# Pre-normalising x by its RMS before the transposes, with the prologue of the ACT, DVE and PE streams reordered to match

A Trainium2 kernel in raw Bass, reviewed for correctness before it was run.

## The reference

~~~python
import math
import jax
import jax.numpy as jnp
from jax import lax
import numpy as np
D_MODEL = 2048
BATCH = 1
SEQ = 256
DEPTH = 1
CHUNK = 64
NORM_EPS = 1e-6
RWKV_HEAD_DIM = 64
RWKV_HEADS = D_MODEL // RWKV_HEAD_DIM
RWKV_DECAY_LORA = 96
RWKV_AAA_LORA = 96
RWKV_GATE_LORA = 256
RWKV_GN_EPS = 64e-5
GDN_HEAD_DIM = 128
GDN_HEADS = D_MODEL // GDN_HEAD_DIM
GDN_CONV = 4
D_FF = -(-8 * D_MODEL // (3 * 256)) * 256
RWKV_SPLITS = (D_MODEL, D_MODEL, D_MODEL, RWKV_DECAY_LORA, RWKV_AAA_LORA, RWKV_GATE_LORA)
RWKV_COLS = sum(RWKV_SPLITS)
IN_SPLITS = (RWKV_COLS, 3 * D_MODEL, D_MODEL, GDN_HEADS, GDN_HEADS, D_MODEL, D_MODEL)
IN_COLS = sum(IN_SPLITS)
kernel_name = 'hybrid_rwkv7_gdn_sandwich_block'
def _split(t, sizes):
    return jnp.split(t, [int(s) for s in np.cumsum(sizes)[:-1]], axis=-1)
def rmsnorm(x, w, eps=NORM_EPS):
    xf = x.astype(jnp.float32)
    y = xf * lax.rsqrt(jnp.mean(xf * xf, axis=-1, keepdims=True) + eps)
    return (y * w.astype(jnp.float32)).astype(x.dtype)
def l2norm(x, eps=1e-6):
    xf = x.astype(jnp.float32)
    return xf * lax.rsqrt(jnp.sum(xf * xf, axis=-1, keepdims=True) + eps)
def token_shift(x):
    return jnp.pad(x, ((0, 0), (1, 0), (0, 0)))[:, :-1]
def causal_depthwise_conv(x, w):
    k_width, chans = w.shape
    return lax.conv_general_dilated(
        x, w[:, None, :].astype(x.dtype), window_strides=(1,),
        padding=[(k_width - 1, 0)], dimension_numbers=('NWC', 'WIO', 'NWC'),
        feature_group_count=chans)
def rwkv7_recurrence(r, w, k, v, a, b):
    bsz, _, heads, n = r.shape
    def step(state, inp):
        r_t, w_t, k_t, v_t, a_t, b_t = inp
        sa = jnp.einsum('bhvk,bhk->bhv', state, a_t)
        state = (state * w_t[:, :, None, :] + sa[..., None] * b_t[:, :, None, :]
                 + v_t[..., None] * k_t[:, :, None, :])
        return state, jnp.einsum('bhvk,bhk->bhv', state, r_t)
    xs = tuple(jnp.moveaxis(t, 1, 0) for t in (r, w, k, v, a, b))
    s0 = jnp.zeros((bsz, heads, n, n), jnp.float32)
    _, y = lax.scan(step, s0, xs)
    return jnp.moveaxis(y, 0, 1)
def gated_delta_rule_chunked(q, k, v, g, beta):
    bsz, seq, heads, dk = q.shape
    dv = v.shape[-1]
    n_chunks = seq // CHUNK
    def blocks(t):
        t = t.reshape((bsz, n_chunks, CHUNK, heads) + t.shape[3:])
        return jnp.moveaxis(t, 3, 1)
    q, k, v, g, beta = blocks(q), blocks(k), blocks(v), blocks(g), blocks(beta)
    gc = jnp.cumsum(g, axis=-1)
    causal = jnp.tril(jnp.ones((CHUNK, CHUNK), bool))
    strict = jnp.tril(jnp.ones((CHUNK, CHUNK), bool), -1)
    decay = jnp.exp(jnp.where(causal, gc[..., :, None] - gc[..., None, :], -jnp.inf))
    kb = k * beta[..., None]
    vb = v * beta[..., None]
    lower = jnp.where(strict, jnp.einsum('bhncd,bhnsd->bhncs', kb, k) * decay, 0.0)
    eye = jnp.eye(CHUNK, dtype=q.dtype)
    tmat = lax.linalg.triangular_solve(eye + lower, jnp.broadcast_to(eye, lower.shape),
                                       left_side=True, lower=True)
    u = tmat @ vb
    wk = tmat @ (kb * jnp.exp(gc)[..., None])
    qk = jnp.einsum('bhncd,bhnsd->bhncs', q, k) * decay
    q_dec = q * jnp.exp(gc)[..., None]
    k_dec = k * jnp.exp(gc[..., -1:] - gc)[..., None]
    g_last = jnp.exp(gc[..., -1])
    def step(state, inp):
        u_i, w_i, qk_i, qd_i, kd_i, gl_i = inp
        v_new = u_i - w_i @ state
        o_i = qd_i @ state + qk_i @ v_new
        state = state * gl_i[..., None, None] + jnp.swapaxes(kd_i, -1, -2) @ v_new
        return state, o_i
    xs = tuple(jnp.moveaxis(t, 2, 0) for t in (u, wk, qk, q_dec, k_dec, g_last))
    s0 = jnp.zeros((bsz, heads, dk, dv), jnp.float32)
    _, o = lax.scan(step, s0, xs)
    o = jnp.moveaxis(o, 0, 2)
    return jnp.moveaxis(o, 1, 3).reshape(bsz, seq, heads, dv)
def hybrid_layer(x, norm_mix_pre, norm_mix_post, norm_ffn_pre, norm_ffn_post, w_in,
                 rwkv_mix, rwkv_w0, rwkv_w2, rwkv_a0, rwkv_a2, rwkv_g2, rwkv_k_k, rwkv_k_a,
                 rwkv_r_k, rwkv_ln_w, rwkv_ln_b, gdn_conv_w, gdn_a_log, gdn_dt_bias,
                 gdn_norm_w, w_out, ffn_w_gate, ffn_w_up, ffn_w_down):
    bsz, seq, d = x.shape
    f32 = jnp.float32
    rwkv_heads = lambda t: t.reshape(bsz, seq, RWKV_HEADS, RWKV_HEAD_DIM)
    gdn_heads = lambda t: t.reshape(bsz, seq, GDN_HEADS, GDN_HEAD_DIM)
    xn = rmsnorm(x, norm_mix_pre)
    p = (xn @ w_in).astype(f32)
    p_rwkv, p_qkv, p_z, p_beta, p_alpha, p_gate_a, p_gate_b = _split(p, IN_SPLITS)
    p_rwkv = p_rwkv + (token_shift(p_rwkv) - p_rwkv) * rwkv_mix.astype(f32)
    r, k, v, lw, la, lg = _split(p_rwkv, RWKV_SPLITS)
    w_log = -jax.nn.softplus(-(rwkv_w0.astype(f32) + jnp.tanh(lw) @ rwkv_w2.astype(f32))) - 0.5
    decay = jnp.exp(-jnp.exp(w_log))
    a = jax.nn.sigmoid(rwkv_a0.astype(f32) + la @ rwkv_a2.astype(f32))
    out_gate = jax.nn.sigmoid(lg) @ rwkv_g2.astype(f32)
    kk = l2norm(rwkv_heads(k * rwkv_k_k.astype(f32)))
    k = k * (1.0 + (a - 1.0) * rwkv_k_a.astype(f32))
    rh, kh, vh, ah = rwkv_heads(r), rwkv_heads(k), rwkv_heads(v), rwkv_heads(a)
    y = rwkv7_recurrence(rh, rwkv_heads(decay), kh, vh, -kk, kk * ah)
    mu = jnp.mean(y, axis=-1, keepdims=True)
    var = jnp.mean(jnp.square(y - mu), axis=-1, keepdims=True)
    y = ((y - mu) * lax.rsqrt(var + RWKV_GN_EPS)).reshape(bsz, seq, d) * rwkv_ln_w.astype(f32) + rwkv_ln_b.astype(f32)
    bonus = jnp.sum(rh * kh * rwkv_r_k.astype(f32), axis=-1, keepdims=True) * vh
    y_a = (y + bonus.reshape(bsz, seq, d)) * out_gate
    qkv = jax.nn.silu(causal_depthwise_conv(p_qkv, gdn_conv_w.astype(f32)))
    q, k, v = _split(qkv, (d, d, d))
    q = l2norm(gdn_heads(q)) * GDN_HEAD_DIM ** -0.5
    k = l2norm(gdn_heads(k))
    beta = jax.nn.sigmoid(p_beta)
    g = -jnp.exp(gdn_a_log.astype(f32)) * jax.nn.softplus(p_alpha + gdn_dt_bias.astype(f32))
    o = gated_delta_rule_chunked(q, k, gdn_heads(v), g, beta)
    o = rmsnorm(o, gdn_norm_w) * jax.nn.silu(gdn_heads(p_z))
    y_b = o.reshape(bsz, seq, d)
    mixed = jax.nn.sigmoid(p_gate_a) * y_a + jax.nn.sigmoid(p_gate_b) * y_b
    x = x + rmsnorm(mixed.astype(x.dtype) @ w_out, norm_mix_post)
    xn = rmsnorm(x, norm_ffn_pre)
    hidden = jax.nn.silu(xn @ ffn_w_gate) * (xn @ ffn_w_up)
    return x + rmsnorm(hidden @ ffn_w_down, norm_ffn_post)
def setup_inputs(seed: int = 0) -> dict:
    key = jax.random.key(seed)
    ks = jax.random.split(key, 26)
    L, D = DEPTH, D_MODEL
    nrm = lambda kk, shape, s: s * jax.random.normal(kk, shape, jnp.float32)
    gain = lambda kk, shape: 1.0 + nrm(kk, shape, 0.05)
    dt = jnp.exp(jax.random.uniform(ks[21], (L, GDN_HEADS), jnp.float32, math.log(1e-3), math.log(1e-1)))
    return {
        'x': nrm(ks[0], (BATCH, SEQ, D), 1.0),
        'norm_mix_pre': gain(ks[1], (L, D)),
        'norm_mix_post': gain(ks[2], (L, D)),
        'norm_ffn_pre': gain(ks[3], (L, D)),
        'norm_ffn_post': gain(ks[4], (L, D)),
        'w_in': nrm(ks[5], (L, D, IN_COLS), D ** -0.5),
        'rwkv_mix': jax.random.uniform(ks[6], (L, RWKV_COLS), jnp.float32),
        'rwkv_w0': jnp.linspace(-5.0, 1.0, D, dtype=jnp.float32)[None, :] + nrm(ks[7], (L, D), 0.1),
        'rwkv_w2': nrm(ks[8], (L, RWKV_DECAY_LORA, D), 0.1 * RWKV_DECAY_LORA ** -0.5),
        'rwkv_a0': nrm(ks[9], (L, D), 0.1),
        'rwkv_a2': nrm(ks[10], (L, RWKV_AAA_LORA, D), 0.1 * RWKV_AAA_LORA ** -0.5),
        'rwkv_g2': nrm(ks[11], (L, RWKV_GATE_LORA, D), RWKV_GATE_LORA ** -0.5),
        'rwkv_k_k': 0.85 + nrm(ks[12], (L, D), 0.05),
        'rwkv_k_a': gain(ks[13], (L, D)),
        'rwkv_r_k': nrm(ks[14], (L, RWKV_HEADS, RWKV_HEAD_DIM), 0.1),
        'rwkv_ln_w': gain(ks[15], (L, D)),
        'rwkv_ln_b': nrm(ks[16], (L, D), 0.02),
        'gdn_conv_w': nrm(ks[17], (L, GDN_CONV, 3 * D), GDN_CONV ** -0.5),
        'gdn_a_log': jnp.log(jax.random.uniform(ks[18], (L, GDN_HEADS), jnp.float32, 1.0, 16.0)),
        'gdn_dt_bias': dt + jnp.log(-jnp.expm1(-dt)),
        'gdn_norm_w': gain(ks[19], (L, GDN_HEAD_DIM)),
        'w_out': nrm(ks[20], (L, D, D), D ** -0.5),
        'ffn_w_gate': nrm(ks[22], (L, D, D_FF), D ** -0.5),
        'ffn_w_up': nrm(ks[23], (L, D, D_FF), D ** -0.5),
        'ffn_w_down': nrm(ks[24], (L, D_FF, D), D_FF ** -0.5),
    }
def reference(x, norm_mix_pre, norm_mix_post, norm_ffn_pre, norm_ffn_post, w_in,
              rwkv_mix, rwkv_w0, rwkv_w2, rwkv_a0, rwkv_a2, rwkv_g2, rwkv_k_k, rwkv_k_a,
              rwkv_r_k, rwkv_ln_w, rwkv_ln_b, gdn_conv_w, gdn_a_log, gdn_dt_bias,
              gdn_norm_w, w_out, ffn_w_gate, ffn_w_up, ffn_w_down):
    h = x
    for l in range(DEPTH):
        h = hybrid_layer(h, norm_mix_pre[l], norm_mix_post[l], norm_ffn_pre[l], norm_ffn_post[l],
                         w_in[l], rwkv_mix[l], rwkv_w0[l], rwkv_w2[l], rwkv_a0[l], rwkv_a2[l],
                         rwkv_g2[l], rwkv_k_k[l], rwkv_k_a[l], rwkv_r_k[l], rwkv_ln_w[l],
                         rwkv_ln_b[l], gdn_conv_w[l], gdn_a_log[l], gdn_dt_bias[l],
                         gdn_norm_w[l], w_out[l], ffn_w_gate[l], ffn_w_up[l], ffn_w_down[l])
    return h
_drawn_inputs = setup_inputs
def setup_inputs(seed=0):
    import zlib
    import numpy as np
    out = dict(_drawn_inputs(seed))
    spreads = {}
    factors = {'rwkv_w2': 8.0, 'rwkv_k_k': 4.411, 'rwkv_ln_b': 5.102}
    for name, (base, spread) in spreads.items():
        noise = np.random.default_rng([zlib.crc32(name.encode()), seed]).standard_normal(out[name].shape)
        drawn = base * np.exp(spread * noise) if base else spread * noise
        out[name] = jnp.asarray(drawn.astype(out[name].dtype))
    for name, factor in factors.items():
        out[name] = (out[name] * factor).astype(out[name].dtype)
    return out
~~~

## The kernel before

This version passed the check below.

Parts that the change does not touch are left out, as marked.

~~~python
from contextlib import ExitStack
import math
import numpy as np
import concourse.bass as bass
from concourse import mybir
F32 = mybir.dt.float32
F32R = mybir.dt.float32r
I32 = mybir.dt.int32
ALU = mybir.AluOpType
ACT = mybir.ActivationFunctionType
AX = mybir.AxisListType
P = 128
D = 2048
T = 256
NT = T // P
KC = D // P
NU = D // P
CH = 64
RH = 64
BK = 32
FF = 5632
FB = FF // 512
FKC = FF // P
LORA_W, LORA_A, LORA_G = 96, 96, 256
COL_LORA = 3 * D
COL_QKV = 3 * D + LORA_W + LORA_A + LORA_G
COL_Z = COL_QKV + 3 * D
COL_BETA = COL_Z + D
COL_GATE = COL_BETA + 32
NORM_EPS = 1e-6
GN_EPS = 64e-5
KAPPA = math.exp(-0.5)
PW = 384
QU = 24
QL = 16
LW = 480
QBUF = 4
LEAD = 2
FIRST = 18
(MIX_R, MIX_K, MIX_V, W0, A0, K_K, K_A, R_K) = range(8)
TAP = (8, 11, 16, 19)
NORM1, NORM2 = 14, 15
OMM, OKA, HW0, HA0 = 22, 25, 26, 27
NPAR = 28
class Steps:
    def __init__(self, sem, names):
        self.sem, self.names, self.n, self.next = sem, list(names), len(names), 0
# ... lines 48 to 54 left out
    def step(self, name, ins):
        ins.then_inc(self.sem, self.at(name))
def rsqrt_names(tag):
    return [f"{tag}{i}" for i in range(11)]
def rsqrt(nc, dve, done, tag, unit, y, v, t, lag=0):
    names = iter(rsqrt_names(tag))
    def step(ins):
        name = next(names)
        done.step(name, ins)
        dve.wait_ge(done.sem, done.after(name, unit, lag))
    step(nc.vector.tensor_scalar(y.bitcast(I32), v.bitcast(I32), -0.5, 1597463007.0, ALU.mult, ALU.add))
    step(nc.vector.tensor_scalar(v, v, -0.5, None, ALU.mult))
    for _ in range(3):
        step(nc.vector.tensor_tensor(t, y, y, ALU.mult))
        step(nc.vector.tensor_tensor(t, t, v, ALU.mult))
        step(nc.vector.scalar_tensor_tensor(y, t, 1.5, y, ALU.add, ALU.mult))
def build(nc, a, out):
    with ExitStack() as ctx:
        def sb(name, shape, dt=F32, c=ctx):
            return c.enter_context(nc.sbuf_tensor(name, shape, dt))
        def sem(name):
            return ctx.enter_context(nc.semaphore(name))
        ps = ctx.enter_context(nc.psum_tensor("ps", [P, 8, 512], F32))
        xh = sb("xh", [P, KC, T], F32R)
        xl = sb("xl", [P, KC, T], F32R)
        ident = sb("ident", [P, P])
        par = sb("par", [P, NPAR, NU])
        par2 = par[:].rearrange("p a b -> p (a b)")
        rx = sb("rx", [P, NT])
        keep = sb("keep", [P, KC, T])
        mixT = keep
        weights_in = [sem(f"weights_in{i}") for i in range(3)]
        small_in = sem("small_in")
        rows_in = sem("rows_in")
        tiles = sem("tiles")
        x_in = [sem(f"x_in{i}") for i in range(2)]
        masks_made = sem("masks_made")
        hi_ready, lo_ready = sem("hi_ready"), sem("lo_ready")
        quantum_done, pass_out = sem("quantum_done"), sem("pass_out")
        front_sem = [sem(f"{e}_front") for e in ("pe", "act", "dve", "pool")]
        back_sem = [sem(f"{e}_back") for e in ("pe", "act", "dve", "pool")]
        lora_in, gate_in, lnw_in, lnb_in = sem("lora_in"), sem("gate_in"), sem("lnw_in"), sem("lnb_in")
        w_in3 = a["w_in"][0].rearrange("(kc p) n -> p kc n", p=P)
        mix_ctx = ctx.enter_context(ExitStack())
        def mb(name, shape, dt=F32):
            return sb(name, shape, dt, mix_ctx)
        raw = [mb(f"raw{i}", [P, 8, PW]) for i in range(3)]
        pu = mb("pu", [P, NT, 3 * PW])
        hi = [mb(f"hi{i}", [P, 2, PW], F32R) for i in range(QBUF)]
        lo = [mb(f"lo{i}", [P, 2, PW], F32R) for i in range(QBUF)]
        tlw = mb("tlw", [LORA_W, T])
        tla = mb("tla", [LORA_A, T])
# ... lines 107 to 123 left out
        def columns(j, u):
# ... lines 125 to 128 left out
            return [COL_Z + u * P, COL_GATE + u * P, COL_GATE + D + u * P]
        def load_unit_weights(sp, u):
            for i in range(6):
                j, half = i // 2, i % 2
                fill = 4 + i
                sp.wait_ge(lo_ready, 24 * u + (4 * fill - 8))
                for seg, col in enumerate(columns(j, u)):
                    sp.dma_start(raw[fill % 3][:, :, seg * P:(seg + 1) * P],
                                 w_in3[:, 8 * half:8 * half + 8, bass.ds(col, P)]
                                 ).then_inc(weights_in[fill % 3], 16)
        def count(u, q):
            return q if u is None else QU * u + (QL + q)
        def raw_quantum(u, q):
            if u is None:
                return raw[(q // 4) % 3][:].rearrange("p a b -> p (a b)")[:, LW * (q % 4):LW * (q % 4) + LW]
            return raw[(q // 4 + 1) % 3][:, 2 * (q % 4):2 * (q % 4) + 2, :]
        def split_of(tiles_, u, q):
            if u is None:
                return tiles_[q % QBUF][:].rearrange("p a b -> p (a b)")[:, 0:LW]
            return tiles_[q % QBUF][:]
        def split_hi(act, u, q):
            fill = q // 4 + (0 if u is None else 4)
            arrived = 48 * (fill // 3 + 1)
            act.wait_ge(weights_in[fill % 3], arrived if u is None else 96 * u + arrived)
            if not (u is None and q < QBUF):
                act.wait_ge(quantum_done, count(u, q + 1 - QBUF))
            nc.scalar.activation(split_of(hi, u, q), raw_quantum(u, q), ACT.Copy).then_inc(hi_ready, 1)
        def split_lo(dve, u, q):
            dve.wait_ge(hi_ready, count(u, q + 1))
            nc.vector.tensor_tensor(split_of(lo, u, q), raw_quantum(u, q),
                                    split_of(hi, u, q).bitcast(F32), ALU.subtract).then_inc(lo_ready, 1)
        def product(o, kc, t, high, low):
            xs = slice(t * P, (t + 1) * P)
            nc.tensor.matmul(o, xh[:, kc, xs], high, start=kc == 0, stop=False)
            nc.tensor.matmul(o, xh[:, kc, xs], low, start=False, stop=False)
            return nc.tensor.matmul(o, xl[:, kc, xs], high, start=False, stop=kc == KC - 1)
        def project(pe, u, q):
            j = q // 8
            if q % 8 == 0 and not (isinstance(u, int) and u + j == 0):
                pe.wait_ge(pass_out, 3 * u + (2 + j))
            pe.wait_ge(lo_ready, count(u, q + 1))
            for k in range(2):
                for t in range(NT):
                    last = product(ps[:, 6 + t, 0:PW], 2 * (q % 8) + k, t, hi[q % QBUF][:, k, :], lo[q % QBUF][:, k, :])
            last.then_inc(quantum_done, 1)
        def project_lora(pe, q):
            pe.wait_ge(lo_ready, count(None, q + 1))
            for t in range(NT):
                last = product(ps[:, 4 + t, 0:LW], q, t, split_of(hi, None, q), split_of(lo, None, q))
            last.then_inc(quantum_done, 1)
        def take_out(act, u, j):
            act.wait_ge(quantum_done, count(u, 8 * (j + 1)))
            for t in range(NT):
                last = nc.scalar.activation(pu[:, t, (j % 3) * PW:(j % 3 + 1) * PW], ps[:, 6 + t, 0:PW], ACT.Copy,
                                            scale=rx[:, t:t + 1])
            last.then_inc(pass_out, 1)
        def pass_columns(u, j):
            return 3 * u + (3 + j)
        G8 = range(KC // 2)
        pre_dve = Steps(sem("pre_dve"), ["par"] + [f"lo{g}" for g in G8] + ["var"] + rsqrt_names("rs")
                        + ["omm", "oka", "hw0", "ha0", "lomm0", "lomm1", "lomm2", "lomm3", "gnw"]
                        + ["shift0", "shift1", "shift2", "shift3", "tlg", "beta", "y", "ymax", "yabs", "sp", "g"])
        pre_act = Steps(sem("pre_act"), [f"hi{g}" for g in G8] + ["ss0", "ss1"]
                        + ["un0", "un1", "un2", "un3", "tlw", "tla", "tlg", "beta", "alog", "exp", "ln"])
        pre_pe = Steps(sem("pre_pe"), ["par"] + [f"x{g}" for g in G8] + ["lora"])
        def transpose_x_pe(pe, done, src, read_out, groups=G8):
            for g in groups:
                if g >= 4:
                    pe.wait_ge(read_out.sem, read_out.after(f"lo{g - 4}"))
                for k in range(2):
                    for t in range(NT):
                        last = nc.tensor.transpose(ps[:, g % 4, k * T + t * P:k * T + (t + 1) * P],
                                                   src[:, t, (2 * g + k) * P:(2 * g + k + 1) * P], ident[:])
                done.step(f"x{g}", last)
        def transpose_x_act(act, done, turned, weight, groups=G8):
            for g in groups:
                act.wait_ge(turned.sem, turned.after(f"x{g}"))
                for k in range(2):
                    kc = 2 * g + k
                    last = nc.scalar.activation(xh[:, kc, :], ps[:, g % 4, k * T:(k + 1) * T], ACT.Copy,
                                                scale=par[:, weight, kc:kc + 1])
                done.step(f"hi{g}", last)
        def transpose_x_dve(dve, done, high, weight, groups=G8):
            for g in groups:
                dve.wait_ge(high.sem, high.after(f"hi{g}"))
                for k in range(2):
                    kc = 2 * g + k
                    last = nc.vector.scalar_tensor_tensor(
                        xl[:, kc, :], ps[:, g % 4, k * T:(k + 1) * T], par[:, weight, kc:kc + 1],
                        xh[:, kc, :].bitcast(F32), ALU.mult, ALU.subtract)
                done.step(f"lo{g}", last)
        w2s = mb("w2s", [LORA_W, P])
        a2s = mb("a2s", [LORA_A, P])
# ... lines 222 to 228 left out
            g2 = a["rwkv_g2"][0].rearrange("(k p) n -> p k n", p=P)
            eng.dma_start(g2s[:], g2[:, :, bass.ds(u * P, P)]).then_inc(gate_in, 16)
        def load_lnw(eng, u):
            eng.dma_start(lnw[:], a["rwkv_ln_w"][0][bass.ds(u * P, P)].partition_broadcast(P)).then_inc(lnw_in, 16)
        def load_lnb(eng, u):
            eng.dma_start(lnb[:], a["rwkv_ln_b"][0][bass.ds(u * P, P)].partition_broadcast(P)).then_inc(lnb_in, 16)
        N_SMALL = 7
        N_ROWS = 14
        with ExitStack() as c1:
            def tb(name, shape, dt=F32):
                return sb(name, shape, dt, c1)
            xt = tb("xt", [P, NT, D])
            junk = tb("junk", [P, D])
            prow = [tb(f"prow{i}", [P, P]) for i in range(3)]
            ss = tb("ss", [P, NT])
            rt = tb("rt", [P, NT])
            lp = tb("lp", [P, NT, 480])
            lmix = tb("lmix", [P, 4])
            lomm = tb("lomm", [P, 4])
            lf = tb("lf", [P, 4, T])
            alog = tb("alog", [P, NU])
            dtb = tb("dtb", [P, NU])
            sp1 = tb("sp1", [P, NT, NU])
            sp2 = tb("sp2", [P, NT, NU])
            wide = tb("wide", [P, P])
            lora_cols = ((0, LORA_W), (LORA_W, LORA_A), (LORA_W + LORA_A, P), (LORA_W + LORA_A + P, P))
            def rows(v):
                return v.rearrange("(u p) -> u p", p=P)
            mix = a["rwkv_mix"][0]
            with nc.Block() as block:
                @block.sync
                def _(sp):
                    x2d = a["x"][0].rearrange("(t p) n -> p t n", p=P)
                    for i in range(2):
                        sp.dma_start(xt[:, :, i * D // 2:(i + 1) * D // 2], x2d[:, :, i * D // 2:(i + 1) * D // 2]
                                     ).then_inc(x_in[i], 16)
                    for fill in range(4):
                        if fill >= 3:
                            sp.wait_ge(lo_ready, 4 * fill - 8)
                        for at, col, n in ((0, COL_LORA, 224), (224, COL_LORA + 224, 224), (448, COL_BETA, 32)):
                            to = raw[fill % 3][:].rearrange("p a b -> p (a b)")[:, 0:4 * LW]
                            sp.dma_start(to.rearrange("p (k n) -> p k n", k=4)[:, :, at:at + n],
                                         w_in3[:, 4 * fill:4 * fill + 4, col:col + n]
                                         ).then_inc(weights_in[fill % 3], 16)
                    load_unit_weights(sp, 0)
                @block.gpsimd
                def _(pool):
                    made = [0]
                    def chain(ins):
                        made[0] += 1
                        ins.then_inc(masks_made, 1)
# ... lines 280 to 320 left out
                    nc.gpsimd.memset(st_eps[:, 0:4], GN_EPS)
                    nc.gpsimd.memset(st_eps[:, 4:6], NORM_EPS)
                @block.scalar
                def _(act):
                    A, D_, Pe = pre_act, pre_dve, pre_pe
                    vecs = [mix[0:D], mix[D:2 * D], mix[2 * D:3 * D], a["rwkv_w0"][0], a["rwkv_a0"][0],
                            a["rwkv_k_k"][0], a["rwkv_k_a"][0], a["rwkv_r_k"][0].rearrange("h n -> (h n)")]
                    act.dma_start(prow[1][96:112, :], rows(a["norm_mix_pre"][0])).then_inc(rows_in, 16)
                    act.dma_start(prow[1][112:128, :], rows(a["norm_ffn_pre"][0])).then_inc(rows_in, 16)
                    conv = a["gdn_conv_w"][0]
                    for i in range(2):
                        act.dma_start(prow[1][48 * i:48 * i + 48, :], rows(conv[i])).then_inc(rows_in, 16)
                        act.dma_start(prow[2][48 * i:48 * i + 48, :], rows(conv[2 + i])).then_inc(rows_in, 16)
                    for i, v in enumerate(vecs):
                        act.dma_start(prow[0][16 * i:16 * i + 16, :], rows(v)).then_inc(rows_in, 16)
                    act.wait_ge(D_.sem, D_.after("par"))
                    transpose_x_act(act, A, Pe, NORM1, range(0, 6))
                    split_hi(act, None, 0)
                    transpose_x_act(act, A, Pe, NORM1, range(6, 7))
                    split_hi(act, None, 1)
                    transpose_x_act(act, A, Pe, NORM1, range(7, 8))
                    for q in (2, 3, 4):
                        split_hi(act, None, q)
                    for t in range(NT):
                        if t:
                            act.wait_ge(A.sem, A.after("ss0"))
                        A.step(f"ss{t}", nc.scalar.activation(junk[:], xt[:, t, :], ACT.Square,
                                                              accum_out=ss[:, t:t + 1]))
                    with nc.allow_non_contiguous_dma(reason="a few hundred single values"):
                        for i, (c0, n) in enumerate(lora_cols):
                            act.dma_start(lmix[0:n, i:i + 1],
                                          mix[3 * D + c0:3 * D + c0 + n].rearrange("(p a) -> p a", a=1)
                                          ).then_inc(small_in, 16)
                    act.dma_start(alog[:], a["gdn_a_log"][0].partition_broadcast(P)).then_inc(small_in, 16)
                    act.dma_start(dtb[:], a["gdn_dt_bias"][0].partition_broadcast(P)).then_inc(small_in, 16)
                    act.dma_start(gnw[:], a["gdn_norm_w"][0].partition_broadcast(P)).then_inc(small_in, 16)
                    for q in range(5, QL):
                        split_hi(act, None, q)
                    load_lora(act, 0)
                    load_gate(act, 0)
                    load_lnw(act, 0)
                    load_lnb(act, 0)
                    for q in range(2):
                        split_hi(act, 0, q)
                    act.wait_ge(quantum_done, QL)
                    act.wait_ge(D_.sem, D_.after("rs10"))
                    for t in range(NT):
                        nc.scalar.activation(lp[:, t, :], ps[:, 4 + t, 0:LW], ACT.Copy,
                                             scale=rx[:, t:t + 1]).then_inc(pass_out, 1)
                    for q in range(2, 6):
                        split_hi(act, 0, q)
                    act.wait_ge(Pe.sem, Pe.after("lora"))
                    act.wait_ge(D_.sem, D_.after("lomm3"))
                    for i, (_, n) in enumerate(lora_cols):
                        A.step(f"un{i}", nc.scalar.activation(
                            lf[0:n, i, :], ps[0:n, i // 2, (i % 2) * T:(i % 2 + 1) * T], ACT.Copy,
                            scale=lomm[0:n, i:i + 1]))
                    split_hi(act, 0, 6)
                    act.wait_ge(D_.sem, D_.after("shift3"))
                    A.step("tlw", nc.scalar.activation(tlw[:], lf[0:LORA_W, 0, :], ACT.Tanh))
                    A.step("tla", nc.scalar.activation(tla[:], lf[0:LORA_A, 1, :], ACT.Copy))
                    A.step("tlg", nc.scalar.activation(tlg[:], lf[:, 2:4, :], ACT.Tanh, scale=0.5))
                    act.wait_ge(pass_out, 2)
                    A.step("beta", nc.scalar.activation(bg[:, :, 0, :], lp[:, :, 448:464], ACT.Tanh, scale=0.5))
                    A.step("alog", nc.scalar.activation(alog[:], alog[:], ACT.Exp))
                    for q in range(7, 10):
                        split_hi(act, 0, q)
                    take_out(act, 0, 0)
                    act.wait_ge(D_.sem, D_.after("yabs"))
                    A.step("exp", nc.scalar.activation(sp1[:], sp1[:], ACT.Exp))
                    act.wait_ge(A.sem, A.after("exp"))
                    A.step("ln", nc.scalar.activation(sp1[:], sp1[:], ACT.Ln, bias=1.0))
                    for q in range(10, FIRST + LEAD):
                        split_hi(act, 0, q)
                        if q == 17:
                            take_out(act, 0, 1)
                @block.vector
                def _(dve):
                    A, D_, Pe = pre_act, pre_dve, pre_pe
                    def step(name, ins):
                        D_.step(name, ins)
                        dve.wait_ge(D_.sem, D_.after(name))
                    dve.wait_ge(Pe.sem, Pe.after("par"))
                    step("par", nc.vector.tensor_copy(par2[:, 0:352], ps[:, 7, 0:352]))
                    transpose_x_dve(dve, D_, A, NORM1, range(0, 6))
                    split_lo(dve, None, 0)
                    transpose_x_dve(dve, D_, A, NORM1, range(6, 7))
                    split_lo(dve, None, 1)
                    transpose_x_dve(dve, D_, A, NORM1, range(7, 8))
                    for q in (2, 3, 4, 5):
                        split_lo(dve, None, q)
                    dve.wait_ge(A.sem, A.after("ss1"))
                    step("var", nc.vector.tensor_scalar(ss[:], ss[:], 1.0 / D, NORM_EPS, ALU.mult, ALU.add))
                    rsqrt(nc, dve, D_, "rs", 0, rx[:], ss[:], rt[:])
                    for q in (6, 7, 8):
                        split_lo(dve, None, q)
                    for name, src, dst, num, f0, f1 in (("omm", MIX_R, OMM, 3, -1.0, 1.0), ("oka", K_A, OKA, 1, -1.0, 1.0),
                                                        ("hw0", W0, HW0, 1, 0.5, 0.0), ("ha0", A0, HA0, 1, 0.5, 0.0)):
                        step(name, nc.vector.tensor_scalar(par[:, dst:dst + num, :], par[:, src:src + num, :], f0, f1,
                                                           ALU.mult, ALU.add))
                    for q in (9, 10, 11):
                        split_lo(dve, None, q)
                    dve.wait_ge(small_in, 16 * N_SMALL)
                    for i, (_, n) in enumerate(lora_cols):
                        step(f"lomm{i}", nc.vector.tensor_scalar(lomm[0:n, i:i + 1], lmix[0:n, i:i + 1], -1.0, 1.0,
                                                                 ALU.mult, ALU.add))
                    step("gnw", nc.vector.tensor_scalar(gnw[:], gnw[:], 0.25, None, ALU.mult))
                    for q in range(12, QL):
                        split_lo(dve, None, q)
                    for q in range(6):
                        split_lo(dve, 0, q)
# ... lines 432 to 440 left out
                    step("beta", nc.vector.tensor_scalar(bg[:, :, 0, :], bg[:, :, 0, :], 0.5, 0.5, ALU.mult, ALU.add))
                    step("y", nc.vector.tensor_tensor(sp2[:], lp[:, :, 464:480],
                                                      dtb[:].unsqueeze(1).to_broadcast([P, NT, NU]), ALU.add))
                    step("ymax", nc.vector.tensor_scalar(sp1[:], sp2[:], 0.0, -2.0, ALU.max, ALU.mult))
# ... lines 445 to 447 left out
                    dve.wait_ge(A.sem, A.after("ln"))
                    step("sp", nc.vector.scalar_tensor_tensor(sp2[:], sp2[:], 0.0, sp1[:], ALU.max, ALU.add))
                    step("g", nc.vector.scalar_tensor_tensor(
                        bg[:, :, 1, :], sp2[:], -1.0, alog[:].unsqueeze(1).to_broadcast([P, NT, NU]),
                        ALU.mult, ALU.mult))
                    for q in range(11, FIRST + LEAD):
                        split_lo(dve, 0, q)
                @block.tensor
                def _(pe):
                    A, D_, Pe = pre_act, pre_dve, pre_pe
                    pe.wait_ge(masks_made, 2)
                    pe.wait_ge(rows_in, 16 * N_ROWS)
                    for i, nr in enumerate((P, P, 96)):
                        last = nc.tensor.transpose(ps[:, 7, P * i:P * i + nr], prow[i][0:nr, :], ident[0:nr, 0:nr])
                    Pe.step("par", last)
                    pe.wait_ge(x_in[0], 16)
                    transpose_x_pe(pe, Pe, xt, D_, range(0, 4))
                    pe.wait_ge(x_in[1], 16)
                    transpose_x_pe(pe, Pe, xt, D_, range(4, 8))
                    for q in range(QL):
                        pe.wait_ge(D_.sem, D_.after(f"lo{q // 2}"))
                        project_lora(pe, q)
                    for q in range(4):
                        project(pe, 0, q)
                    pe.wait_ge(pass_out, 2)
                    for i, (c0, n) in enumerate(lora_cols):
                        for t in range(NT):
                            last = nc.tensor.transpose(
                                ps[0:n, i // 2, (i % 2) * T + t * P:(i % 2) * T + (t + 1) * P],
                                lp[:, t, c0:c0 + n], ident[:])
                    Pe.step("lora", last)
                    for q in range(4, FIRST):
                        project(pe, 0, q)
        with ExitStack() as c2:
            def tb(name, shape, dt=F32):
                return sb(name, shape, dt, c2)
            up = tb("up", [P, NPAR])
            ub = tb("ub", [P, NT, 2])
# ... lines 486 to 526 left out
            xi = tb("xi", [P, 6, BK])
            xs = tb("xs", [P, 6, BK])
            xt_ = tb("xit", [P, 6, CH])
            yc = tb("yc", [P, 6, BK // 2])
# ... lines 531 to 542 left out
            stt = tb("stt", [P, 6])
            rs = tb("rs", [P, 6])
            rst = tb("rst", [P, 6])
            LV = range(5)
            clear = (sv, xt_)
            QUADS = [slice(BK * q, BK * q + BK) for q in range(P // BK)]
            HALF = [slice(CH * h, CH * h + CH) for h in range(2)]
            CN = range(T // CH)
# ... lines 551 to 555 left out
            dve_names = (["sv"] + [f"c{j}v" for j in range(3)] + ["sr", "sk", "kx"]
                         + [f"c{j}{x}" for j in range(3) for x in "qk"]
                         + ["sig", "al", "cum", "cex", "kf", "kmod", "rr0", "pr", "silu", "nrm", "bon"]
                         + rsqrt_names("n") + ["rq", "rkx", "gcc", "dt0", "dt1", "kk", "kn", "qn",
                                               "aw", "kh", "nege", "wlast", "glast", "kb", "ap", "rr", "bh", "qde",
                                               "tb0", "tb1", "g", "tn0", "tn1", "tn2", "tn3", "xm", "xi", "xs", "tk0", "tk1"]
                         + [f"{x}{i}" for i in range(4) for x in "yxa"]
                         + ["ga", "gz", "gb"])
# ... lines 564 to 566 left out
            act_back = ([f"{x}{c}" for c in CN for x in ("r", "wa", "wb", "ua", "ub", "ya", "yb", "o")
                         if not (x in ("wa", "wb") and c in (0, 3))] + ["ysq", "osq", "mT"])
            dve_back = ([f"{x}{c}" for c in CN for x in ("g", "vn", "sa", "sb", "sg")
                         if not (x == "g" and c == 0) and not (x in ("sa", "sb", "sg") and c == 3)]
                        + ["ys", "nm", "yc", "yv", "ov", "st1", "st2"] + rsqrt_names("r")
                        + ["yn", "ylw", "ybv", "yg", "yga", "mix"])
            E, A, V, G = (Steps(m, names) for m, names in zip(front_sem, (pe_names, act_names, dve_names, pool_names)))
            EB, AB, VB, GB = (Steps(m, names) for m, names in
# ... lines 575 to 644 left out
            def mix_pe(pe, u, prev, more):
# ... lines 646 to 655 left out
                def after(steps, name):
                    wait(pe, steps, name, u)
                pe.wait_ge(pass_out, pass_columns(u, 1))
                if prev:
                    wait(pe, A, "xf1", u, 1)
# ... lines 661 to 823 left out
            def mix_act(act, u, prev, more):
# ... lines 825 to 834 left out
                def after(steps, name):
                    wait(act, steps, name, u)
                def fn(name, o, i, f=ACT.Copy, **kw):
                    A.step(name, nc.scalar.activation(o, i, f, **kw))
                fill(1)
# ... lines 840 to 1245 left out
            with nc.Block() as block:
                @block.sync
                def _(sp):
                    with sp.Fori(1, NU) as u:
                        load_unit_weights(sp, u)
# ... lines 1251 to 1280 left out
        CB = 512
        NB = D // CB
# ... lines 1283 to 1295 left out
        def stage_hi(act, s, n, src):
            if not (isinstance(n, int) and n < 2):
                act.wait_ge(s.used, n - 1)
            nc.scalar.activation(whi[s.par][:], src, ACT.Copy).then_inc(s.hi, 1)
            s.par ^= 1
        def stage_lo(dve, s, n, src):
            dve.wait_ge(s.hi, n + 1)
            nc.vector.tensor_tensor(wlo[s.par][:], src, whi[s.par][:].bitcast(F32), ALU.subtract).then_inc(s.lo, 1)
            s.par ^= 1
        def stage_mm(pe, s, n, left_hi, left_lo, o, first, last):
            pe.wait_ge(s.lo, n + 1)
            for k in range(2):
                for t in range(NT):
# ... lines 1309 to 1318 left out
        post_dve = ["sum", "var"] + rsqrt_names("p") + ["n0", "n1", "a0", "a1"]
        def post_norm_act(act, A, junk, used, n):
            act.wait_ge(used, n)
            for t in range(NT):
# ... lines 1323 to 1344 left out
        with ExitStack() as c3:
# ... lines 1346 to 1348 left out
            S = Stream("out")
            x1_in, row_in = sem("x1_in"), sem("row_in")
            A = Steps(sem("out_act"), ["xh"] + post_act + ["ss0", "ss1", "xs0", "xs1"] + [f"hi{g}" for g in G8])
            V = Steps(sem("out_dve"), ["xl"] + post_dve + ["v2"] + rsqrt_names("q") + [f"lo{g}" for g in G8])
            E = Steps(sem("out_pe"), [f"x{g}" for g in G8])
            w3 = a["w_out"][0].rearrange("(kc p) n -> p kc n", p=P)
            QB = KC // 2
            def quantum(q):
                return wr[:, (q // 2) % 4, 2 * (q % 2):2 * (q % 2) + 2, :]
            with nc.Block() as block:
                @block.sync
                def _(sp):
                    def load(b, i):
                        sp.dma_start(wr[:, i, :, :], w3[:, 4 * i:4 * i + 4, bass.ds(b * CB, CB)]
                                     ).then_inc(S.landed[i], 16)
                    for i in range(4):
                        load(0, i)
                    sp.dma_start(x1[:], a["x"][0].rearrange("(t p) n -> p t n", p=P)).then_inc(x1_in, 16)
                    sp.dma_start(row[:], a["norm_mix_post"][0].partition_broadcast(P)).then_inc(row_in, 16)
                    with sp.Fori(1, NB) as b:
                        for i in range(4):
                            sp.wait_ge(S.lo, b * QB + 2 * i + 2 - QB)
                            load(b, i)
                @block.scalar
                def _(act):
# ... lines 1374 to 1384 left out
                    for t in range(NT):
                        act.wait_ge(V.sem, V.after(f"a{t}"))
                        if t:
                            act.wait_ge(A.sem, A.after("ss0"))
                        A.step(f"ss{t}", nc.scalar.activation(junk[:], x2[:, t, :], ACT.Square,
                                                              accum_out=ssx[:, t:t + 1]))
# ... lines 1391 to 1396 left out
                def _(dve):
# ... lines 1398 to 1407 left out
                    post_norm_dve(dve, A, V, y1[:], x1[:], x2)
                    dve.wait_ge(A.sem, A.after("ss1"))
                    V.step("v2", nc.vector.tensor_scalar(ssx[:], ssx[:], 1.0 / D, NORM_EPS, ALU.mult, ALU.add))
                    dve.wait_ge(V.sem, V.after("v2"))
# ... lines 1412 to 1414 left out
                def _(pe):
                    S.par = 0
                    pe.wait_ge(V.sem, V.after("xl"))
                    with pe.Fori(0, NB) as b:
                        for q in range(QB):
                            stage_mm(pe, S, b * QB + q, xh[:, 2 * q:2 * q + 2, :], xl[:, 2 * q:2 * q + 2, :],
                                     lambda t: ps[:, bass.ds(b * NT + t, 1), :], q == 0, q == QB - 1)
                    pe.wait_ge(A.sem, A.after("xs1"))
                    transpose_x_pe(pe, E, y1, V)
        hidT = sb("hidT", [P, FKC, T])
# ... lines 1425 to 1430 left out
        S = Stream("ffn")
# ... lines 1432 to 1436 left out
        A = Steps(sem("ffn_act"), post_act)
        V = Steps(sem("ffn_dve"), post_dve)
# ... lines 1439 to 1441 left out
        QF = 2 * (KC // 2)
        QD = QF * FB
        JD = FKC // 2
# ... lines 1445 to 1448 left out
        with nc.Block() as block:
            @block.sync
            def _(sp):
                def load(jb, f, first):
                    if not (first and f < 4):
                        sp.wait_ge(S.lo, jb * QF + 2 * f - 6)
                    w = wg if f < 4 else wu
                    kc = 4 * (f % 4)
                    sp.dma_start(wr[:, f % 4, :, :], w[:, kc:kc + 4, bass.ds(jb * CB, CB)]
                                 ).then_inc(S.landed[f % 4], 16)
                for f in range(8):
                    load(0, f, True)
                sp.dma_start(row[:], a["norm_ffn_post"][0].partition_broadcast(P)).then_inc(row2_in, 16)
                with sp.Fori(1, FB) as jb:
                    for f in range(8):
                        load(jb, f, False)
                def load_down(j, s, split):
                    sp.wait_ge(S.lo, split)
                    src = wd[j] if isinstance(j, int) else wd[bass.ds(j, 1)].rearrange("o p k n -> p (o k) n")
                    sp.dma_start(wr[:, 2 * s:2 * s + 2, :, :].rearrange("p k a c -> p k (a c)"), src
# ... lines 1469 to 1471 left out
                with sp.Fori(1, JD // 2) as jj:
                    for s in range(2):
                        load_down(jj * 2 + s, s, jj * (2 * NB) + (QD + (s + 1) * NB - 2 * NB))
                sp.wait_ge(V.sem, V.after("a1"))
                sp.dma_start(out[0].rearrange("(t p) n -> p t n", p=P), y2[:]).then_inc(result_out, 16)
                sp.wait_ge(result_out, 16)
            @block.scalar
            def _(act):
# ... lines 1480 to 1485 left out
                def block_act(jb, first):
                    for q in range(QF):
# ... lines 1488 to 1492 left out
                        if q == 9:
                            act.wait_ge(S.used, jb * QF + QF // 2)
                            nc.scalar.activation(tg_[:], ps[:, 0:2, :], ACT.Tanh, scale=0.5).then_inc(tanh_done, 1)
                block_act(0, True)
                with act.Fori(1, FB) as jb:
                    block_act(jb, False)
                store(FB - 1)
                def down_act(j, s, n, landed):
                    if not isinstance(j, int):
                        act.wait_ge(S.used, n - NB)
                    nc.scalar.activation(hh[s][:], hidT[:, bass.ds(j * 2, 2), :], ACT.Copy).then_inc(left_hi, 1)
                    act.wait_ge(down_in[s], landed)
                    for b in range(NB):
# ... lines 1506 to 1583 left out
_INS = ["x", "norm_mix_pre", "norm_mix_post", "norm_ffn_pre", "norm_ffn_post", "w_in", "rwkv_mix", "rwkv_w0",
        "rwkv_w2", "rwkv_a0", "rwkv_a2", "rwkv_g2", "rwkv_k_k", "rwkv_k_a", "rwkv_r_k", "rwkv_ln_w", "rwkv_ln_b",
        "gdn_conv_w", "gdn_a_log", "gdn_dt_bias", "gdn_norm_w", "w_out", "ffn_w_gate", "ffn_w_up", "ffn_w_down"]
def kernel(**inputs):
# ... lines 1588 to 1591 left out
    for name in _INS:
        v = np.ascontiguousarray(inputs[name])
        arrays[f"in_{name}"] = v
        aps[name] = nc.dram_tensor(f"in_{name}", v.shape, mybir.dt.from_np(v.dtype), kind="ExternalInput").ap()
    out = nc.dram_tensor("out_x", (1, T, D), F32, kind="ExternalOutput").ap()
# ... lines 1597 to 1600 left out
~~~

## The change

The RMS scale of the first norm is applied to the rows of `x` in SBUF before they are transposed, so every later PSUM read-out (`take_out` and the `lp` copies) becomes a plain copy and `rx` need only live in the prologue. `x` is now loaded one token tile at a time, so that the sum of squares and reciprocal root of tile 0 can begin while tile 1 is still arriving. On TensorE the last three transpose groups are interleaved with the first LoRA projection quanta, so that matmuls start before all of `x` is transposed.

~~~diff
--- before.py
+++ after.py
@@ -79,9 +79,8 @@
         xl = sb("xl", [P, KC, T], F32R)
         ident = sb("ident", [P, P])
         par = sb("par", [P, NPAR, NU])
         par2 = par[:].rearrange("p a b -> p (a b)")
-        rx = sb("rx", [P, NT])
         keep = sb("keep", [P, KC, T])
         mixT = keep
         weights_in = [sem(f"weights_in{i}") for i in range(3)]
         small_in = sem("small_in")
@@ -178,18 +177,18 @@
             last.then_inc(quantum_done, 1)
         def take_out(act, u, j):
             act.wait_ge(quantum_done, count(u, 8 * (j + 1)))
             for t in range(NT):
-                last = nc.scalar.activation(pu[:, t, (j % 3) * PW:(j % 3 + 1) * PW], ps[:, 6 + t, 0:PW], ACT.Copy,
-                                            scale=rx[:, t:t + 1])
+                last = nc.scalar.activation(pu[:, t, (j % 3) * PW:(j % 3 + 1) * PW], ps[:, 6 + t, 0:PW], ACT.Copy)
             last.then_inc(pass_out, 1)
         def pass_columns(u, j):
             return 3 * u + (3 + j)
         G8 = range(KC // 2)
-        pre_dve = Steps(sem("pre_dve"), ["par"] + [f"lo{g}" for g in G8] + ["var"] + rsqrt_names("rs")
+        pre_dve = Steps(sem("pre_dve"), ["par", "var0"] + rsqrt_names("rs0_") + ["xs0", "var1"] + rsqrt_names("rs1_") + ["xs1"]
+                        + [f"lo{g}" for g in G8]
                         + ["omm", "oka", "hw0", "ha0", "lomm0", "lomm1", "lomm2", "lomm3", "gnw"]
                         + ["shift0", "shift1", "shift2", "shift3", "tlg", "beta", "y", "ymax", "yabs", "sp", "g"])
-        pre_act = Steps(sem("pre_act"), [f"hi{g}" for g in G8] + ["ss0", "ss1"]
+        pre_act = Steps(sem("pre_act"), ["ss0", "ss1"] + [f"hi{g}" for g in G8]
                         + ["un0", "un1", "un2", "un3", "tlw", "tla", "tlg", "beta", "alog", "exp", "ln"])
         pre_pe = Steps(sem("pre_pe"), ["par"] + [f"x{g}" for g in G8] + ["lora"])
         def transpose_x_pe(pe, done, src, read_out, groups=G8):
             for g in groups:
@@ -240,8 +239,9 @@
             xt = tb("xt", [P, NT, D])
             junk = tb("junk", [P, D])
             prow = [tb(f"prow{i}", [P, P]) for i in range(3)]
             ss = tb("ss", [P, NT])
+            rx = tb("rx", [P, NT])
             rt = tb("rt", [P, NT])
             lp = tb("lp", [P, NT, 480])
             lmix = tb("lmix", [P, 4])
             lomm = tb("lomm", [P, 4])
@@ -257,12 +257,10 @@
             mix = a["rwkv_mix"][0]
             with nc.Block() as block:
                 @block.sync
                 def _(sp):
-                    x2d = a["x"][0].rearrange("(t p) n -> p t n", p=P)
-                    for i in range(2):
-                        sp.dma_start(xt[:, :, i * D // 2:(i + 1) * D // 2], x2d[:, :, i * D // 2:(i + 1) * D // 2]
-                                     ).then_inc(x_in[i], 16)
+                    for t in range(NT):
+                        sp.dma_start(xt[:, t, :], a["x"][0][t * P:(t + 1) * P, :]).then_inc(x_in[t], 16)
                     for fill in range(4):
                         if fill >= 3:
                             sp.wait_ge(lo_ready, 4 * fill - 8)
                         for at, col, n in ((0, COL_LORA, 224), (224, COL_LORA + 224, 224), (448, COL_BETA, 32)):
@@ -332,21 +330,21 @@
                         act.dma_start(prow[1][48 * i:48 * i + 48, :], rows(conv[i])).then_inc(rows_in, 16)
                         act.dma_start(prow[2][48 * i:48 * i + 48, :], rows(conv[2 + i])).then_inc(rows_in, 16)
                     for i, v in enumerate(vecs):
                         act.dma_start(prow[0][16 * i:16 * i + 16, :], rows(v)).then_inc(rows_in, 16)
-                    act.wait_ge(D_.sem, D_.after("par"))
+                    for t in range(NT):
+                        act.wait_ge(x_in[t], 16)
+                        if t:
+                            act.wait_ge(A.sem, A.after("ss0"))
+                        A.step(f"ss{t}", nc.scalar.activation(junk[:], xt[:, t, :], ACT.Square,
+                                                              accum_out=ss[:, t:t + 1]))
                     transpose_x_act(act, A, Pe, NORM1, range(0, 6))
                     split_hi(act, None, 0)
                     transpose_x_act(act, A, Pe, NORM1, range(6, 7))
                     split_hi(act, None, 1)
                     transpose_x_act(act, A, Pe, NORM1, range(7, 8))
                     for q in (2, 3, 4):
                         split_hi(act, None, q)
-                    for t in range(NT):
-                        if t:
-                            act.wait_ge(A.sem, A.after("ss0"))
-                        A.step(f"ss{t}", nc.scalar.activation(junk[:], xt[:, t, :], ACT.Square,
-                                                              accum_out=ss[:, t:t + 1]))
                     with nc.allow_non_contiguous_dma(reason="a few hundred single values"):
                         for i, (c0, n) in enumerate(lora_cols):
                             act.dma_start(lmix[0:n, i:i + 1],
                                           mix[3 * D + c0:3 * D + c0 + n].rearrange("(p a) -> p a", a=1)
@@ -362,12 +360,10 @@
                     load_lnb(act, 0)
                     for q in range(2):
                         split_hi(act, 0, q)
                     act.wait_ge(quantum_done, QL)
-                    act.wait_ge(D_.sem, D_.after("rs10"))
                     for t in range(NT):
-                        nc.scalar.activation(lp[:, t, :], ps[:, 4 + t, 0:LW], ACT.Copy,
-                                             scale=rx[:, t:t + 1]).then_inc(pass_out, 1)
+                        nc.scalar.activation(lp[:, t, :], ps[:, 4 + t, 0:LW], ACT.Copy).then_inc(pass_out, 1)
                     for q in range(2, 6):
                         split_hi(act, 0, q)
                     act.wait_ge(Pe.sem, Pe.after("lora"))
                     act.wait_ge(D_.sem, D_.after("lomm3"))
@@ -401,18 +397,21 @@
                         D_.step(name, ins)
                         dve.wait_ge(D_.sem, D_.after(name))
                     dve.wait_ge(Pe.sem, Pe.after("par"))
                     step("par", nc.vector.tensor_copy(par2[:, 0:352], ps[:, 7, 0:352]))
+                    for t in range(NT):
+                        one = slice(t, t + 1)
+                        dve.wait_ge(A.sem, A.after(f"ss{t}"))
+                        step(f"var{t}", nc.vector.tensor_scalar(ss[:, one], ss[:, one], 1.0 / D, NORM_EPS, ALU.mult, ALU.add))
+                        rsqrt(nc, dve, D_, f"rs{t}_", 0, rx[:, one], ss[:, one], rt[:, one])
+                        D_.step(f"xs{t}", nc.vector.tensor_scalar(xt[:, t, :], xt[:, t, :], rx[:, one], None, ALU.mult))
                     transpose_x_dve(dve, D_, A, NORM1, range(0, 6))
                     split_lo(dve, None, 0)
                     transpose_x_dve(dve, D_, A, NORM1, range(6, 7))
                     split_lo(dve, None, 1)
                     transpose_x_dve(dve, D_, A, NORM1, range(7, 8))
                     for q in (2, 3, 4, 5):
                         split_lo(dve, None, q)
-                    dve.wait_ge(A.sem, A.after("ss1"))
-                    step("var", nc.vector.tensor_scalar(ss[:], ss[:], 1.0 / D, NORM_EPS, ALU.mult, ALU.add))
-                    rsqrt(nc, dve, D_, "rs", 0, rx[:], ss[:], rt[:])
                     for q in (6, 7, 8):
                         split_lo(dve, None, q)
                     for name, src, dst, num, f0, f1 in (("omm", MIX_R, OMM, 3, -1.0, 1.0), ("oka", K_A, OKA, 1, -1.0, 1.0),
                                                         ("hw0", W0, HW0, 1, 0.5, 0.0), ("ha0", A0, HA0, 1, 0.5, 0.0)):
@@ -459,15 +458,15 @@
                     pe.wait_ge(rows_in, 16 * N_ROWS)
                     for i, nr in enumerate((P, P, 96)):
                         last = nc.tensor.transpose(ps[:, 7, P * i:P * i + nr], prow[i][0:nr, :], ident[0:nr, 0:nr])
                     Pe.step("par", last)
-                    pe.wait_ge(x_in[0], 16)
-                    transpose_x_pe(pe, Pe, xt, D_, range(0, 4))
-                    pe.wait_ge(x_in[1], 16)
-                    transpose_x_pe(pe, Pe, xt, D_, range(4, 8))
+                    pe.wait_ge(D_.sem, D_.after("xs1"))
+                    transpose_x_pe(pe, Pe, xt, D_, range(0, 5))
                     for q in range(QL):
                         pe.wait_ge(D_.sem, D_.after(f"lo{q // 2}"))
                         project_lora(pe, q)
+                        if q < 3:
+                            transpose_x_pe(pe, Pe, xt, D_, range(5 + q, 6 + q))
                     for q in range(4):
                         project(pe, 0, q)
                     pe.wait_ge(pass_out, 2)
                     for i, (c0, n) in enumerate(lora_cols):
~~~

## The check

The check is the build for the chip, then a run in the instruction-level simulator with its race detector on. The run must end, and the outputs must be finite and agree with the reference within bounds. The ways it can end:

A. it passes
B. a data race: two accesses to the same memory (SBUF, PSUM or DRAM) that nothing orders, a PSUM bank conflict among them
C. a semaphore race: a wait that different increments can meet, or an increment or clear that is not ordered with a wait and can change what the wait sees
D. deadlock or hang: instructions wait on each other for ever, whether the build finds the cycle, the simulator stops, or the run times out
E. NaN or inf turns up in an output or on the way
F. wrong values: finite, but they differ from the reference by more than the check allows
G. a read of memory that was never written or still holds another tile's data, or an access out of bounds
H. the build refuses the kernel: no space, an operand or instruction that the hardware rules do not allow, or a check of the builder such as low-precision accumulation
I. the chip stops the program with an error

## The review, before the run

**PE against ACT and DVE in the prologue (least trusted).** PE used to issue all eight transpose groups before any `project_lora`. It now issues `transpose_x_pe(pe, Pe, xt, D_, range(0, 5))`, which is x0 to x4. It then enters the q loop, where group 5+q comes after `project_lora(pe, q)`.

- `project_lora(pe, 0)` first executes `pe.wait_ge(lo_ready, count(None, q + 1))`, which is `lo_ready >= 1`.
- In the code shown, only `split_lo` increments `lo_ready`. The first call is `split_lo(dve, None, 0)`, which DVE reaches after `transpose_x_dve(dve, D_, A, NORM1, range(0, 6))`, that is, after lo5.
- lo5 waits for hi5. With the new order of `pre_act` (ss0=1, ss1=2, hi0=3) that is value 8.
- ACT runs `transpose_x_act(act, A, Pe, NORM1, range(0, 6))` before `split_hi(act, None, 0)`. Its g=5 trip waits for x5, which is value 7 on `pre_pe` (par=1, x0=2).
- PE has brought `pre_pe` only to 6 (x4). It issues x5 after `project_lora(pe, 0)`.

The cycle is closed: PE waits for `lo_ready` 1, DVE waits for hi5, ACT waits for x5, and x5 sits behind PE's wait. SP also stops, at fill 3 on `lo_ready >= 4`. No other increment shown can release any of them.

The ACT and DVE group ranges were not changed to match. The same mismatch repeats later: quantum 1 is split after group 6, but x6 follows `project_lora(1)`; quantum 2 is split after group 7, but x7 follows `project_lora(2)`. Six groups up front, with one more after each of q=0 and q=1, would fit the existing ACT and DVE order.

**Progress up to that point.** x4 waits for lo0, which is 28 on `pre_dve` (par 1, var0 2, rs0 3–13, xs0 14, var1 15, rs1 16–26, xs1 27). lo0 needs hi0 and hi0 needs x0, both available. PE's wait on `xs1` needs only the two sums of squares, so execution does reach the cycle.

**Step lists.** The orders of `pre_dve`, `pre_act` and `pre_pe` match the program order of each engine. Each `rsqrt` makes 2 + 3·3 = 11 steps, which agrees with `rsqrt_names`. Safe.

**Removed ACT wait on `par`.** ACT reads `par` only after x0. PE issues x0 after `xs1`, which follows `par` on DVE. Ordered transitively.

**Removed PE waits on `x_in`.** ACT waits for `x_in[t]` before `ss{t}`, DVE waits for `ss{t}` before overwriting `xt[:, t, :]`, and PE waits for `xs1`. Ordered, one DMA of 16 per semaphore.

**In-place scale.** `rsqrt` waits after its last step, so `rx[:, one]` has landed before `xs{t}` reads it. ACT's read of the same `xt` half ended at `ss{t}`. Safe.

**`junk`, `ss`, `rx`, `rt`.** The `ss0` wait orders the second write of `junk`. The column slices are disjoint per tile. `rx` is used only in the prologue in the code shown, so moving it to `c1` is sound, and total space hardly changes.

**PSUM.** Transposes use banks 0–3, with reuse gated by `lo{g-4}`. LoRA accumulates in banks 4 and 5 and the parameters use bank 7. Interleaving transposes among the LoRA accumulations does not share a bank with them, so no `has_written` bits are disturbed.

**Numerics.** Scaling rows before the product is algebraically the same as scaling its output rows. The hi/lo split still covers the scaled value.

Chances: A 2%, B 1%, C 1%, D 94%, E 0%, F 1%, G 0%, H 1%, I 0%.

Forecast: D

## The result

The version deadlocked.

~~~text
DeadlockException: Deadlock detected!
simulate(): machine quiescent with 47 timeline(s) still parked — deadlock:
  core 0 I-1030: parked on SemWait { wait: SyncWait { sync_type: semaphore, id: 96, ant_name: Some("barrier_Pool_Activation_PE_DVE_SP_gather"), wait_mode: sem_ge_imm, wait_value: Some(4), wait_reg: None }, receive_overhead_ns: 8 }
  core 0 I-252: parked on SemWait { wait: SyncWait { sync_type: semaphore, id: 127, ant_name: Some("pre_pe"), wait_mode: sem_ge_imm, wait_value: Some(7), wait_reg: None }, receive_overhead_ns: 8 }
  core 0 I-253: parked on DeviceAcquire { device: Engine { engine: Activation, component: WAIT_STAGE }, role: OTHER, parts: DeviceParts { mask: 65535, mode: 0 } }
  core 0 I-255: parked on DeviceAcquire { device: Engine { engine: Activation, component: WAIT_STAGE }, role: OTHER, parts: DeviceParts { mask: 65535, mode: 0 } }
  core 0 I-257: parked on DeviceAcquire { device: Engine { engine: Activation, component: WAIT_STAGE }, role: OTHER, parts: DeviceParts { mask: 65535, mode: 0 } }
  core 0 I-258: parked on DeviceAcquire { device: Engine { engine: Activation, component: WAIT_STAGE }, role: OTHER, parts: DeviceParts { mask: 65535, mode: 0 } }
  core 0 I-260: parked on DeviceAcquire { device: Engine { engine: Activation, component: WAIT_STAGE }, role: OTHER, parts: DeviceParts { mask: 65535, mode: 0 } }
  core 0 I-262: parked on DeviceAcquire { device: Engine { engine: Activation, component: WAIT_STAGE }, role: OTHER, parts: DeviceParts { mask: 65535, mode: 0 } }
  core 0 I-263: parked on DeviceAcquire { device: Engine { engine: Activation, component: WAIT_STAGE }, role: OTHER, parts: DeviceParts { mask: 65535, mode: 0 } }
  core 0 I-265: parked on DeviceAcquire { device: Engine { engine: Activation, component: WAIT_STAGE }, role: OTHER, parts: DeviceParts { mask: 65535, mode: 0 } }
  core 0 I-475: parked on SemWait { wait: SyncWait { sync_type: semaphore, id: 126, ant_name: Some("pre_act"), wait_mode: sem_ge_imm, wait_value: Some(8), wait_reg: None }, receive_overhead_ns: 7 }
  core 0 I-476: parked on DeviceAcquire { device: Engine { engine: DVE, component: WAIT_STAGE }, role: OTHER, parts: DeviceParts { mask: 65535, mode: 0 } }
  core 0 I-478: parked on DeviceAcquire { device: Engine { engine: DVE, component: WAIT_STAGE }, role: OTHER, parts: DeviceParts { mask: 65535, mode: 0 } }
  core 0 I-480: parked on DeviceAcquire { device: Engine { engine: DVE, component: WAIT_STAGE }, role: OTHER, parts: DeviceParts { mask: 65535, mode: 0 } }
[cut]
~~~

## The repair

A later version passed the same check. Against the failing version:

~~~diff
--- before.py
+++ after.py
@@ -454,24 +454,24 @@
                 @block.tensor
                 def _(pe):
                     A, D_, Pe = pre_act, pre_dve, pre_pe
                     pe.wait_ge(masks_made, 2)
                     pe.wait_ge(rows_in, 16 * N_ROWS)
                     for i, nr in enumerate((P, P, 96)):
                         last = nc.tensor.transpose(ps[:, 7, P * i:P * i + nr], prow[i][0:nr, :], ident[0:nr, 0:nr])
                     Pe.step("par", last)
                     pe.wait_ge(D_.sem, D_.after("xs1"))
-                    transpose_x_pe(pe, Pe, xt, D_, range(0, 5))
+                    transpose_x_pe(pe, Pe, xt, D_, range(0, 6))
                     for q in range(QL):
                         pe.wait_ge(D_.sem, D_.after(f"lo{q // 2}"))
                         project_lora(pe, q)
-                        if q < 3:
-                            transpose_x_pe(pe, Pe, xt, D_, range(5 + q, 6 + q))
+                        if q < 2:
+                            transpose_x_pe(pe, Pe, xt, D_, range(6 + q, 7 + q))
                     for q in range(4):
                         project(pe, 0, q)
                     pe.wait_ge(pass_out, 2)
                     for i, (c0, n) in enumerate(lora_cols):
                         for t in range(NT):
                             last = nc.tensor.transpose(
                                 ps[0:n, i // 2, (i % 2) * T + t * P:(i % 2) * T + (t + 1) * P],
                                 lp[:, t, c0:c0 + n], ident[:])
                     Pe.step("lora", last)
~~~

## Which parts matter

Each of these was run through the same check:

- only the part of the repair at lines 463 to 463 (from `transpose_x_pe(pe, Pe, xt, D_, range(0, 5))`) of the failing version: was refused by the build ("AssertionError: ('x5', 'x6') /   line 468, in _: transpose_x_pe(pe, Pe, xt, D_, range(5 + q, 6 + q)) /   line 201, in transpose_x_pe: done.step(f"x{g}", last)")
- only the part of the repair at lines 467 to 468 (from `if q < 3:`) of the failing version: was refused by the build ("AssertionError: ('x6', 'x5') /   line 468, in _: transpose_x_pe(pe, Pe, xt, D_, range(6 + q, 7 + q)) /   line 201, in transpose_x_pe: done.step(f"x{g}", last)")

## Why

**The fault.** TensorE was given a new order of transposes, while the ACT and DVE streams kept group ranges that do not fit it. In PE's program the order is:

1. `transpose_x_pe(pe, Pe, xt, D_, range(0, 5))`, which makes x0 to x4.
2. At q=0, `project_lora(pe, q)`, whose first line is `pe.wait_ge(lo_ready, count(None, q + 1))`, that is `lo_ready` at 1.
3. Only then `transpose_x_pe(pe, Pe, xt, D_, range(5 + q, 6 + q))`, which makes x5.

In ACT's program, `transpose_x_act(act, A, Pe, NORM1, range(0, 6))` comes first and needs x5 for its last group. `split_hi(act, None, 0)` comes after it. In DVE's program, `transpose_x_dve(dve, D_, A, NORM1, range(0, 6))` comes first and needs hi5. `split_lo(dve, None, 0)`, the first increment of `lo_ready`, comes after it.

So PE waits for `lo_ready` 1, which DVE gives only after lo5. DVE waits for hi5. ACT waits for x5, which stands behind PE's own wait.

**The message.** In `pre_pe`, par is 1 and x0 is 2, so x4 is 6 and x5 is 7. The printed wait is `pre_pe` at 7. In `pre_act`, ss0 and ss1 are 1 and 2 and hi0 is 3, so hi5 is 8. The printed wait is `pre_act` at 8. The Activation and DVE entries at `WAIT_STAGE` are consistent with instructions queued behind those two waits.

**The repair.** `range(0, 6)` puts x5 before the first quantum's wait. ACT can then reach `split_hi(act, None, 0)` and DVE can reach `split_lo(dve, None, 0)`. The `if q < 2` pair puts x6 after quantum 0 and x7 after quantum 1. This fits ACT and DVE, since they split quantum 1 after group 6 and quantum 2 after group 7. It removes the cycle itself; no wait was weakened and no check was silenced.

**The parts.** Neither part can stand alone, and the runs show why.

- With only `range(0, 6)`, the loop still starts at group 5. The build stops on `('x5', 'x6')`, because x5 would be stepped twice.
- With only the loop lines changed, x5 is never made and the build stops on `('x6', 'x5')`.

Both are refusals of the step order when the kernel is built, so neither run says anything about the deadlock. They show that the two places are one change.

**What has no part in it.** The repaired version keeps the rest of the change and passes. That covers the scaling of `xt` in place, the move of `rx`, the per-tile load of `x`, the new step lists, the removed `scale=rx[:, t:t + 1]` operands, the removed `par` wait on ACT and the removed `x_in` waits on PE.

**Not settled.** The tool text is cut before any line identifiable as PE's or SP's, so PE's wait on `lo_ready` is read from the code. The same misfit one group later (quantum 1 before x6, quantum 2 before x7) was never reached. Shortening the first ACT and DVE ranges to five groups, with the later ones shifted to match, should also break the cycle; not run.

## On a chip

The program would hang on a chip too, because the cycle lies in the order of waits in three instruction streams and no timing can undo it; not run on a chip. The Trainium skill's page "Debugging Trainium Hangs" names an unsatisfiable set of semaphore waits as a cause of kernel hangs, and the page "TensorE: Matmul & The Clock Gate" says that matmuls (a PE transpose is one) start in program order and that only weight loads are pulled ahead.

## The review in hindsight

The review was right in both letter and cause. The deciding step was to write out, for x5, what stands before it on PE and what needs it on ACT: "PE has brought `pre_pe` only to 6 (x4). It issues x5 after `project_lora(pe, 0)`." It had followed `lo_ready` back through DVE and ACT to the same x5.

Its step counts were 7 for x5 and 8 for hi5, and both appear in the tool's message. It also checked that execution gets as far as the cycle: PE's `xs1` wait is met, and so is x4's wait for lo0. That argued against an earlier stop at those two waits.

The cure it sketched, "Six groups up front, with one more after each of q=0 and q=1", is the repair that passed.

## What to carry to other kernels

When one engine's stream is reordered so that producing work is interleaved with consuming work, write the new order beside the unchanged streams of the engines it trades semaphores with. For each wait that was moved earlier, follow its increment back engine by engine, and check that nothing on that path stands behind the wait itself. A split point that appears in several streams, such as a `range` of groups before the first quantum, has to be compared across all of them: here PE must make, before its first `lo_ready` wait, at least the groups that ACT and DVE go through before the first split. The version before made all eight there and passed. Here its two places on PE also had to change together, and the ordered step names caught a half change when the kernel was built.
